# A change to a kernel

A Trainium2 kernel in raw Bass. Each change is traced through the code before it is run; then its result is given, and at the end why.

## The inputs

From the reference program:

~~~python
D_MODEL = 2048
BATCH = 1
SEQ = 256
DEPTH = 1
CHUNK = 64
QBLOCK = 128
EPS = 1e-6
MLA_HEADS = 8
MLA_NOPE = 128
MLA_ROPE = 64
MLA_V = 128
MLA_QK = MLA_NOPE + MLA_ROPE
Q_LORA = 512
KV_LORA = 256
ROPE_THETA = 10000.0
DSA_HEADS = 8
DSA_HD = 128
IDX_HEADS = 16
IDX_HD = 64
DSA_TOPK = 256
REL_BUCKETS = 32
REL_MAX_DIST = 128
PEER_HEADS = 8
PEER_NKEYS = 128
PEER_EXPERTS = PEER_NKEYS * PEER_NKEYS
PEER_DKEY = 256
PEER_TOPK = 16
MIX_WIDTH = MLA_HEADS * MLA_V + DSA_HEADS * DSA_HD
IN_SPLITS = (Q_LORA, KV_LORA, MLA_ROPE,
             DSA_HEADS * DSA_HD, DSA_HEADS * DSA_HD, DSA_HEADS * DSA_HD,
             IDX_HEADS * IDX_HD, IDX_HD, IDX_HEADS)
IN_WIDTH = sum(IN_SPLITS)
IN_OFFSETS = tuple(int(o) for o in np.cumsum(IN_SPLITS)[:-1])
kernel_name = "hybrid_mla_dsa_peer_block"
_drawn_inputs = setup_inputs
def setup_inputs(seed: int = 0) -> dict:
    key = jax.random.key(seed)
    ks = jax.random.split(key, 20)
    f32 = jnp.float32
    def nrm(k, shape, scale):
        return jax.random.normal(k, shape, f32) * scale
    def gain(k, shape):
        return 1.0 + 0.01 * jax.random.normal(k, shape, f32)
    return {
        "x": nrm(ks[0], (BATCH, SEQ, D_MODEL), 1.0),
        "g_attn": gain(ks[1], (DEPTH, D_MODEL)),
        "w_in": nrm(ks[2], (DEPTH, D_MODEL, IN_WIDTH), D_MODEL ** -0.5),
        "g_cq": gain(ks[3], (DEPTH, Q_LORA)),
        "g_ckv": gain(ks[4], (DEPTH, KV_LORA)),
        "w_uq": nrm(ks[5], (DEPTH, Q_LORA, MLA_HEADS * MLA_QK), Q_LORA ** -0.5),
        "w_ukv": nrm(ks[6], (DEPTH, KV_LORA, MLA_HEADS * (MLA_NOPE + MLA_V)), KV_LORA ** -0.5),
        "g_mla_q": gain(ks[7], (DEPTH, MLA_QK)),
        "g_mla_k": gain(ks[8], (DEPTH, MLA_QK)),
        "g_dsa_q": gain(ks[9], (DEPTH, DSA_HD)),
        "g_dsa_k": gain(ks[10], (DEPTH, DSA_HD)),
        "rel_bias": nrm(ks[11], (REL_BUCKETS, DSA_HEADS), 0.5),
        "w_o": nrm(ks[12], (DEPTH, MIX_WIDTH, D_MODEL), MIX_WIDTH ** -0.5),
        "g_ffn": gain(ks[13], (DEPTH, D_MODEL)),
        "w_pq": nrm(ks[14], (DEPTH, D_MODEL, PEER_HEADS * PEER_DKEY), D_MODEL ** -0.5),
        "sub_keys": nrm(ks[15], (DEPTH, PEER_HEADS, 2, PEER_NKEYS, PEER_DKEY // 2), (PEER_DKEY // 2) ** -0.5),
        "u_tab": nrm(ks[16], (DEPTH, PEER_EXPERTS, D_MODEL), D_MODEL ** -0.5),
        "v_tab": nrm(ks[17], (DEPTH, PEER_EXPERTS, D_MODEL), PEER_HEADS ** -0.5),
    }
def setup_inputs(seed=0):
    import zlib
    import numpy as np
    out = dict(_drawn_inputs(seed))
    spreads = {}
    factors = {'g_cq': 8.0,
     'g_ckv': 7.848,
     'g_mla_q': 8.0,
     'g_mla_k': 8.0,
     'g_dsa_q': 41.918,
     'g_dsa_k': 42.111,
     'g_ffn': 24.16,
     'rel_bias': 6.302}
    for name, (base, spread) in spreads.items():
        noise = np.random.default_rng([zlib.crc32(name.encode()), seed]).standard_normal(out[name].shape)
        drawn = base * np.exp(spread * noise) if base else spread * noise
        out[name] = __import__('jax').numpy.asarray(drawn.astype(out[name].dtype))
    for name, factor in factors.items():
        out[name] = (out[name] * factor).astype(out[name].dtype)
    return out
~~~

## The kernel

This version passes the check below. Parts that the changes do not touch are left out, as marked.

~~~python
import math
from contextlib import ExitStack
import concourse.bass as bass
import numpy as np
from concourse import mybir
def build_block(nc, io):
    F32 = mybir.dt.float32
    F32R = mybir.dt.float32r
    U32 = mybir.dt.uint32
    ALU = mybir.AluOpType
    ACT = mybir.ActivationFunctionType
    AX = mybir.AxisListType.X
    ds = bass.ds
    P = 128
    SEQ, D = io["x"].shape
    TT = SEQ // P
    KD = D // P
    IN_W = io["w_in"].shape[1]
    QL, CKV, ROPE = 512, 256, 64
    NH, NOPE, HD = 8, 128, 128
# ... lines 21 to 23 left out
    TOPK, NKEY = 16, 128
# ... lines 25 to 34 left out
    UNIT = 1024
    SKEW = 16
    PIECE = UNIT // 2
    NRAW, NPART = 4, 4
    N_IN = -(-IN_W // 512)
    LAST_W = IN_W - 512 * (N_IN - 1)
    U_IN, U_WO, U_PQ = 8 * N_IN, 8 * (D // 512), 2 * 16
    NX = 4
    XW = D // NX
    B_IN = 0
    B_WO = B_IN + U_IN
    B_PQ = B_WO + U_WO
    B_U = B_PQ + U_PQ
    SHARE = 4
    N_SP = P - P // SHARE
    N_DN = SEQ - N_SP
    NRING, NROW = 4, 5
    N_PICK = NH * TOPK
    N_OWN = N_PICK * N_SP // P
    N_TURN = N_PICK - N_OWN
# ... lines 55 to 57 left out
    with ExitStack() as ctx:
        def sb(name, shape, dt=F32):
            return ctx.enter_context(nc.sbuf_tensor(name, shape, dt))
        def sem(name):
            return ctx.enter_context(nc.semaphore(name))
        with ExitStack() as split_ctx:
            def split_sb(name, shape):
                return split_ctx.enter_context(nc.sbuf_tensor(name, shape, F32R))
            hT_hi = split_sb("hT_hi", [P, KD, SEQ])
            hT_lo = split_sb("hT_lo", [P, KD, SEQ])
            whi = [split_sb(f"w_hi{i}", [P, PIECE]) for i in range(NPART)]
            wlo = [split_sb(f"w_lo{i}", [P, PIECE]) for i in range(NPART)]
        late = sb("late", [P, 2 * KD * SEQ + 2 * NPART * PIECE])
        acts = sb("acts", [P, NKEY * SEQ])
        raw_all = sb("raw", [P, NRAW * UNIT])
        raw = [raw_all[:, UNIT * i:UNIT * i + UNIT] for i in range(NRAW)]
        ident = sb("ident", [P, P])
# ... lines 75 to 79 left out
        early = sb("early", [P, 1536])
        stat = sb("stat", [P, 288])
        junk = sb("junk", [P, 192], mybir.dt.bfloat16)
        ps = ctx.enter_context(nc.psum_tensor("ps", [P, 8, 512], F32))
# ... lines 84 to 94 left out
        def region(at, n):
            return acts[:, at:at + n]
# ... lines 97 to 127 left out
        x2 = [region(A_X2 + D * b, D) for b in range(TT)]
        x2n = [region(D * b, D) for b in range(TT)]
        A_QR = TT * D
        qr = region(A_QR, 16 * SEQ).rearrange("p (c t) -> p c t", c=16)
        A_SUBK = A_X2 + TT * D
        subk = region(A_SUBK, 16 * NKEY).rearrange("p (c n) -> p c n", c=16)
        A_HF = NKEY * N_DN
        A_HS = A_HF + KD * N_DN
        A_ACC = A_HS + 2 * D
        A_ROW = A_ACC + D
        assert A_ROW + D <= NKEY * SEQ
        hF = region(A_HF, KD * N_DN).rearrange("p (k t) -> p k t", k=KD)
        hs = [region(A_HS + D * i, D) for i in range(2)]
        acc = region(A_ACC, D)
        acc_copy = region(A_HF, D)
        lent = hs[1]
        lenders, helpers = [slice(i, P, SHARE) for i in range(SHARE - 1)], slice(SHARE - 1, P, SHARE)
        row = [region(A_ROW, D)] + [late[:, (2 + i) * D:(3 + i) * D] for i in range(4)]
        ring = [raw_all[:, 2 * UNIT * i:2 * UNIT * i + 2 * UNIT] for i in range(2)] + [late[:, 2 * UNIT * i:2 * UNIT * i + 2 * UNIT] for i in range(2)]
        idx = sel[:, 0:N_PICK].bitcast(U32)
        w_sp = sel[:, N_PICK:2 * N_PICK]
# ... lines 149 to 166 stand in the diff
        o_rest = [acts[0:P, 26 * N_DN:26 * N_DN + D], acts[0:N_DN - P, 26 * N_DN + D:26 * N_DN + 2 * D]]
        outT = region(52 * N_DN, KD * N_DN).rearrange("p (k t) -> p k t", k=KD)
        assert 2 * D <= 26 * N_DN
        ss_x, rs_x = stat[:, 0:2], stat[:, 2:4]
        ss_c, rs_c = stat[:, 4:8], stat[:, 8:12]
# ... lines 172 to 179 left out
        raw_ready = [sem(f"raw_ready{i}") for i in range(NRAW)]
        hi_done, lo_done, piece_used = sem("hi_done"), sem("lo_done"), sem("piece_used")
# ... lines 182 to 185 left out
        x_back, subk_in, x2_done, x2_stored, x2_back = sem("x_back"), sem("subk_in"), sem("x2_done"), sem("x2_stored"), sem("x2_back")
# ... lines 187 to 194 left out
        qr_done, score_mm, score_done = sem("qr_done"), sem("score_mm"), sem("score_done")
        head_step, slot_ready, cexp_done, slot_done = sem("head_step"), sem("slot_ready"), sem("cexp_done"), sem("slot_done")
        slotT_mm, slotT_done, ones_set, applied = sem("slotT_mm"), sem("slotT_done"), sem("ones_set"), sem("applied")
# ... lines 198 to 200 left out
        unit_used, row_used = sem("unit_used"), sem("row_used")
        hF_done, gain_row_in, hs_ready, idx_ready = sem("hF_done"), sem("gain_row_in"), sem("hs_ready"), sem("idx_ready")
        hs_in, idx_in, gsp_in, mask_set, acc_set, turn_kept = sem("hs_in"), sem("idx_in"), sem("gsp_in"), sem("mask_set"), sem("acc_set"), sem("turn_kept")
        lent_in, acc_sum = sem("lent_in"), sem("acc_sum")
        gsp_ready, a_done, w_ready, acc_in = sem("gsp_ready"), sem("a_done"), sem("w_ready"), sem("acc_in")
# ... lines 206 to 233 left out
        for b, slot_no in ((0, 26), (1, 28)):
# ... lines 235 to 246 left out
        SELECT_AT = 38
# ... lines 248 to 260 left out
        def side_bank(x):
            return 4 + x % 4
        NT = 6
        def norm_bank(k):
# ... lines 265 to 270 stand in the diff
            return FIRST_G + 2 * g
        def pair_bank(p):
            return (p + 4) % 8
        block = ctx.enter_context(nc.Block())
        def width(n):
            return LAST_W if isinstance(n, int) and n == N_IN - 1 else 512
        @block.sync
        def _(sp):
            def load(u, j, src):
                if not (isinstance(u, int) and u < NRAW):
                    sp.wait_ge(lo_done, u * 2 - 2 * (NRAW - 1))
                dst = raw[j % NRAW][:, 0:src.free_size()]
                if len(src.shape) == 3:
                    dst = dst.rearrange("p (k n) -> p k n", k=src.shape[1])
                sp.dma_start(dst, src).then_inc(raw_ready[j % NRAW], 16)
            win = io["w_in"].rearrange("(k p) n -> p k n", p=P)
            for n in range(8):
                k = slice(2 * n, 2 * n + 2)
# ... lines 289 to 292 left out
            sp.dma_start(ident[:, :], io["ident"]).then_inc(const_in, 16)
# ... lines 294 to 340 left out
            for n in range(4):
                sp.wait_ge(out_ready, 4 * n + 4)
                cols = slice(n * 512, n * 512 + 512)
# ... lines 344 to 349 left out
        def _(pool):
            pool.dma_start(acts[0:32, A_BIAS:A_BIAS + 512], io["bucket_hot"]).then_inc(hot_in, 16)
            pool.dma_start(acts[0:32, A_BIAS + 512:A_BIAS + 520], io["rel_bias"]).then_inc(hot_in, 16)
            pool.dma_start(iota[:, :], io["iota"]).then_inc(mask_in, 16)
            pool.dma_start(early[:, 1280:1408], io["rope_tab"]).then_inc(mask_in, 16)
            pool.dma_start(early[:, 512:1024], io["chunk_mask"]).then_inc(mask_in, 16)
            pool.dma_start(early[:, 1408:1536], io["rope_gain"].to_broadcast([P, 128])).then_inc(mask_in, 16)
            x_cols, x_rows = acts[:, 0:TT * D].rearrange("p (b d) -> p b d", b=TT), io["x"].rearrange("(b p) d -> p b d", p=P)
            for n in range(NX):
                pool.wait_ge(piece_used, 2 * n + 2)
                cols = slice(n * XW, n * XW + XW)
                pool.dma_start(x_cols[:, :, cols], x_rows[:, :, cols]).then_inc(x_in[n], 16)
            for i in range(6):
                pool.wait_ge(piece_used, 10 + 4 * i)
# ... lines 364 to 366 left out
            pool.wait_ge(piece_used, 48)
            pool.dma_start(io["bias_scratch"], acts[0:8, A_VEC:A_VEC + 512].unsqueeze(1).to_broadcast([8, SKEW, 512])).then_inc(vec_out, 16)
            pool.wait_ge(vec_out, 16)
            for b in range(TT):
                for p in range(0, P, SKEW):
                    first = SEQ - 1 - b * P - p
                    src = bass.AP(io["bias_scratch"].tensor, first, [[511, SKEW], [512 * SKEW, NH], [1, SEQ]])
                    pool.dma_start(bias[b][p:p + SKEW], src).then_inc(bias_in, 16)
            pool.wait_ge(logit_mm, 8)
            pool.dma_start(acts[:, A_X2:A_X2 + TT * D].rearrange("p (b d) -> p b d", b=TT), io["x"].rearrange("(b p) d -> p b d", p=P)).then_inc(x_back, 16)
            pool.wait_ge(ylo_done, 8)
            pool.dma_start(subk, io["sub_keys"]).then_inc(subk_in, 16)
            pool.dma_start(row[0], io["g_row"].to_broadcast([P, D])).then_inc(gain_row_in, 16)
            pool.wait_ge(x2_done, 16)
# ... lines 381 to 425 stand in the diff
        def _(act):
            links = [0]
            def link(*ins):
                for i in ins:
# ... lines 430 to 432 left out
            def split_hi(u, j, w=PIECE):
                act.wait_ge(raw_ready[j % NRAW], (u - j % NRAW) * (16 // NRAW) + 16)
                for half in range(2):
                    if not (isinstance(u, int) and 2 * u + half < NPART):
                        act.wait_ge(piece_used, u * 2 + (half + 1 - NPART))
                    nc.scalar.activation(whi[(2 * j + half) % NPART][:, 0:w], raw[j % NRAW][:, half * w:half * w + w], ACT.Copy).then_inc(hi_done, 1)
            def norm_square(nth, xs, junk_to, b, n):
# ... lines 440 to 443 left out
                cols = slice(n * XW, n * XW + XW)
                nc.scalar.activation(junk_to[b][:, cols], xs[b][:, cols], ACT.Square, accum_out=ss_part[:, b, n:n + 1]).then_inc(x_sq, 1)
            def norm_root(nth):
                act.wait_ge(x_sum, nth + 1)
                nc.scalar.activation(rs_x, ss_x, ACT.Sqrt, bias=eps[:, :], scale=1.0 / D).then_inc(x_root, 1)
# ... lines 449 to 472 left out
            def exps(j):
                S = P * (JOBS[j][2] + 1)
# ... lines 475 to 480 left out
            def probT_out(j):
                S = P * (JOBS[j][2] + 1)
# ... lines 483 to 507 left out
            for s in range(SLOTS):
# ... lines 509 to 548 left out
                for c in range(2 * (s - 1 - DOTS_AT), 2 * (s - 1 - DOTS_AT) + 2):
                    if 0 <= c < DOTS:
                        S = P * (c // (IH // 2) + 1)
# ... lines 552 to 561 left out
                for j, at in enumerate(JOB_AT):
                    if s == at + 2:
                        exps(j)
                for j, at in enumerate(JOB_AT):
                    if s == at + 3:
                        probT_out(j)
                for j, at in enumerate(JOB_AT):
                    if s == at + 4:
                        y_out(j)
            for i in range(4):
                for j in range(4):
                    split_hi(B_WO + 16 + 4 * i + j, j)
                if i:
                    for b in range(TT):
                        norm_square(1, x2, x2n, b, i - 1)
            split_hi(B_PQ, 0)
            nc.scalar.activation(table_warm, eps[:, :], ACT.Sqrt)
            split_hi(B_PQ + 1, 1)
            for b in range(TT):
                norm_square(1, x2, x2n, b, NX - 1)
# ... lines 582 to 607 stand in the diff
                dst = acts_c[c]
                if c >= FIRST_G:
                    dst = gelu_buf[c % 2]
                    if c >= FIRST_G + 2:
                        act.wait_ge(applied, c - FIRST_G - 1)
                nc.scalar.activation(dst, ps[:, c % 4, 0:N_DN], ACT.Gelu).then_inc(gelu_done, 1)
            def hot_scale(g):
                act.wait_ge(hot_eq, g + 1)
                for k in range(4):
                    nc.scalar.activation(hot0[:, k, :], hot0[:, k, :], ACT.Copy, scale=slotT[:, 2, 4 * g + k:4 * g + k + 1]).then_inc(hot_done, 1)
            scale_after = {group_chunk(g) - 1: g for g in range(N_GRP)}
            def odd_unit(c):
                act.wait_ge(unit_used, c + 1 - NRING)
                src = io["u_tab"] if c < NKEY else io["v_tab"]
                act.dma_start(ring[c % NRING], src[c % NKEY * P:c % NKEY * P + P, :]).then_inc(unit_in[c % NRING], 16)
            for c in range(NKEY):
                gelu(c)
                if c % 2:
                    odd_unit(c + NRING)
                if c == FIRST_G - 1:
                    act.wait_ge(slot_ready, TT * NH)
# ... lines 629 to 639 stand in the diff
                                     ACT.Copy).then_inc(outT_done, 1)
        @block.vector
        def _(dve):
            links = [0]
            V = nc.vector
            def link(*ins):
                for i in ins:
                    i.then_inc(dve_chain, 1)
                links[0] += len(ins)
# ... lines 649 to 658 stand in the diff
            def norm_reciprocal(nth):
                dve.wait_ge(x_root, nth + 1)
                V.reciprocal(rs_x, rs_x).then_inc(rs_ready, 1)
            def norm_lo(nth, gain, k):
                dve.wait_ge(hThi_done, nth * KD + k + 1)
                V.scalar_tensor_tensor(hT_lo[:, k, :], norm_chunk(nth, k), gains[:, gain + k:gain + k + 1],
                                       hT_hi[:, k, :].bitcast(F32), ALU.mult, ALU.subtract).then_inc(hTlo_done, 1)
# ... lines 666 to 668 left out
            for u in range(16):
                split_lo(u, u)
                for k in range(2 * u + 2, min(2 * u + 4, KD)):
                    norm_lo(0, G_ATTN, k)
                if u == 9:
                    dve.wait_ge(vec_mm, 1)
                    V.tensor_copy(acts[0:8, A_VEC:A_VEC + 512], ps[0:8, 7, :]).then_inc(vec_ready, 1)
# ... lines 676 to 682 left out
            half = ROPE // 2
# ... lines 684 to 706 left out
            def score_keys(c):
                b, pr = c // (IH // 2), c % (IH // 2)
                S = P * (b + 1)
                acc = work[b][:, 0:S]
# ... lines 711 to 729 left out
            def logits(j):
                g, pr, b = JOBS[j]
                S = P * (b + 1)
# ... lines 733 to 736 left out
                for hh in range(2):
                    h = 2 * pr + hh
                    add = bias[b][:, h, 0:S] if g else chunk_mask[:, b, 0:S]
# ... lines 740 to 743 left out
            def normalise(j):
                S = P * (JOBS[j][2] + 1)
# ... lines 746 to 757 left out
            def residual(i):
# ... lines 759 to 764 left out
                for b in range(TT):
                    cols = x2[b][:, n * 512:n * 512 + 512]
                    V.tensor_tensor(cols, ps[:, 2 * (i % 2) + b, :], cols, ALU.add).then_inc(x2_done, 1)
            for s in range(SLOTS):
# ... lines 769 to 812 left out
                turn = s - SELECT_AT
# ... lines 814 to 819 left out
                if 0 <= turn - 4 * TT < TT:
                    b = turn - 4 * TT
                    S = P * (b + 1)
# ... lines 823 to 830 left out
                if s in (ROOT2_AT, ROOT2_AT + 1):
                    b = s - ROOT2_AT
                    kd = proj[b][:, O_KD:O_VD].rearrange("p (h d) -> p h d", h=NH)
                    V.tensor_tensor(kd, kd, per_head(b, 3, HD), ALU.mult).then_inc(tok_ready, 1)
# ... lines 835 to 845 left out
            for i in range(4):
                for j in range(4):
                    split_lo(B_WO + 16 + 4 * i + j, j)
                    if j == 1:
                        residual(3 + i)
            split_lo(B_PQ, 0)
            residual(7)
            split_lo(B_PQ + 1, 1)
# ... lines 854 to 856 left out
            for b in range(TT):
                V.tensor_scalar(diag[b], ident[:, :], rs_x[:, b:b + 1], None, ALU.mult).then_inc(diag_done, 1)
# ... lines 859 to 861 left out
            for j in range(2, 4):
                split_lo(B_PQ + j, j)
                for k in range(8 * (j - 2), 8 * (j - 2) + 8, 4):
                    n0 = P // SHARE
# ... lines 866 to 909 stand in the diff
                for n in range(rows_done[0], rows_done[0] + count):
                    dve.wait_ge(row_in[n % NROW], 16 * (n // NROW + 1))
                    if n < N_OWN:
                        turn = n // N_TURN
                        if n % N_TURN == 0:
                            dve.wait_ge(hs_in, 32 if turn < 2 else 48)
                        V.scalar_tensor_tensor(row[n % NROW], row[n % NROW], 1.0, hs[turn % 2], ALU.mult, ALU.mult,
                                               accum_out=a_sel[:, n:n + 1]).then_inc(row_used, 1)
                    else:
# ... lines 919 to 933 stand in the diff
                    dve.wait_ge(gate_mm, g)
                for f, dst in ((1, hot1), (0, hot0)):
                    ins = V.tensor_tensor(dst, iota[:, :].unsqueeze(1).to_broadcast([P, 4, P]),
                                          slotT[:, f, 4 * g:4 * g + 4].unsqueeze(2).to_broadcast([P, 4, P]), ALU.is_equal)
                ins.then_inc(hot_eq, 1)
# ... lines 939 to 945 stand in the diff
                    dve.wait_ge(applied, applies_made[0])
                a = acts_e[:, :, 4 * g:4 * g + 4].rearrange("p e t -> p t e")
                V.tensor_tensor(a, a, ps[:, 4 + g % 2, :].rearrange("p (t e) -> p t e", t=4), ALU.mult).then_inc(gated, 1)
                gates_made[0] += 1
            def apply(c):
                dve.wait_ge(gelu_done, c + 1)
                if c == FIRST_G:
                    dve.wait_ge(ones_set, 1)
                if gates_made[0]:
                    dve.wait_ge(gated, gates_made[0])
                V.tensor_tensor(acts_c[c], acts_c[c], gelu_buf[c % 2], ALU.mult).then_inc(applied, 1)
                applies_made[0] += 1
            dve.wait_ge(cexp_done, 1)
            gates = slot[:, 2, :].rearrange("p (h j) -> p h j", j=TOPK)
            link(V.tensor_reduce(gate_sum[:, 0, :], gates, AX, ALU.add))
            link(V.reciprocal(gate_sum[:, 1, :], gate_sum[:, 0, :]))
            V.tensor_tensor(gates, gates, gate_sum[:, 1, :].unsqueeze(2).to_broadcast([P, TT * NH, TOPK]), ALU.mult).then_inc(slot_done, 1)
            dve.wait_ge(slot_done, 1)
            V.tensor_copy(w_sp, slot[:, 2, 0:N_PICK]).then_inc(gsp_ready, 1)
# ... lines 965 to 967 left out
            dve.wait_ge(slotT_mm, TT)
            n0 = P // SHARE
            V.tensor_copy(slotT[:, :, 0:n0], ps[:, 6, 0:384].rearrange("p (f t) -> p f t", f=3)[:, :, helpers]).then_inc(slotT_done, 1)
            V.tensor_copy(slotT[:, :, n0:N_DN], ps[:, 7, 0:384].rearrange("p (f t) -> p f t", f=3)).then_inc(slotT_done, 1)
# ... lines 972 to 974 left out
            next_row()
# ... lines 976 to 978 left out
            next_row()
            gate(1)
            g = 2
            for c in range(FIRST_G + 4, NKEY):
                if c % 2 == 0:
                    hots(g)
                else:
                    gate(g)
                    g += 1
# ... lines 988 to 1008 stand in the diff
                    V.tensor_copy(acc_copy, acc).then_inc(turn_kept, 1)
                    dve.wait_ge(turn_kept, turn + 1)
                    V.tensor_scalar(acc, acc, own_row, None, ALU.mult).then_inc(acc_set, 1)
                    dve.wait_ge(acc_set, turn + 2)
            dve.wait_ge(lent_in, 48)
            V.tensor_tensor(acc, acc, lent, ALU.add).then_inc(acc_sum, 1)
            dve.wait_ge(x2_back, 32)
            for p in range(KD // 2):
                dve.wait_ge(outT_mm, p + 1)
                cols = slice(256 * p, 256 * p + 256)
                for part in range(2):
                    rows = x_rest[part].shape[0]
                    V.tensor_tensor(o_rest[part][:, cols], ps[0:rows, pair_bank(p), 256 * part:256 * part + 256], x_rest[part][:, cols], ALU.add).then_inc(out_ready, 1)
        @block.tensor
        def _(pe):
            mm = nc.tensor.matmul
# ... lines 1025 to 1030 left out
            def tall_unit(u, j, k0, par, w, start, stop):
                for kk in range(2):
                    k, part = k0 + kk, (2 * j + kk) % NPART
                    pe.wait_ge(lo_done, u * 2 + (kk + 1))
# ... lines 1035 to 1056 left out
            def indexer_dots(c):
                b, pr = c // (IH // 2), c % (IH // 2)
                S = P * (b + 1)
# ... lines 1060 to 1065 left out
            def products(j):
                g, pr, b = JOBS[j]
                S = P * (b + 1)
# ... lines 1069 to 1113 left out
            for s in range(SLOTS):
# ... lines 1115 to 1158 left out
                for j, at in enumerate(JOB_AT):
                    if s == at + 3:
                        values(j)
            pe.wait_ge(ylo_done, 8)
            with pe.Fori(0, 2) as i:
                for par in range(2):
                    pe.wait_ge(x2_done, i * 4 + (2 * par + 6))
                    for j in range(4):
                        tall_unit(i * 8 + (B_WO + 16 + 4 * par + j), j, NH + 2 * j, par, 512, j == 0, j == 3)
# ... lines 1168 to 1170 left out
            def wide_piece(i, base, j, c):
                pe.wait_ge(lo_done, i * 8 + (2 * base + j + 1))
                for kk in range(4):
                    k = 4 * (j % 4) + kk
                    w = slice(kk * P, kk * P + P)
                    out = ps[:, c, 0:SEQ]
                    mm(out, whi[j % NPART][:, w], hT_hi[:, k, :], start=k == 0, stop=False)
# ... lines 1178 to 1214 stand in the diff
                ins.then_inc(unit_used, 1)
            def slot_transposes():
                pe.wait_ge(slot_done, 1)
                for b in range(TT):
                    for f in range(3):
                        ins = nc.tensor.transpose(ps[:, 6 + b, f * P:f * P + P], slot[:, f, b * P:b * P + P], ident[:, :])
                    ins.then_inc(slotT_mm, 1)
            def gate_group(g, par, first):
                if not first:
                    pe.wait_ge(gated, g - 1)
                pe.wait_ge(hot_done, g * 4 + 4)
                for k in range(4):
                    ins = mm(ps[:, 4 + par, k * P:k * P + P], hot1[:, k, :], hot0[:, k, :], start=True, stop=True)
# ... lines 1228 to 1231 left out
            with pe.Fori(1, FG) as i:
# ... lines 1233 to 1246 left out
            def out_transposes(p):
                pe.wait_ge(outT_done, p + 1)
                for part, t0, rows in ((0, N_DN - P, P), (1, 0, N_DN - P)):
                    for k in range(2):
                        at = 256 * part + P * k
                        ins = nc.tensor.transpose(ps[0:rows, pair_bank(p), at:at + P], outT[:, 2 * p + k, t0:t0 + rows], ident[:, :])
                ins.then_inc(outT_mm, 1)
            def v_chunk(i, q, first=False, last=False):
                pe.wait_ge(unit_in[q], i * 16 + (16 * NKEY // NRING + 16))
                for k in range(KD):
                    if first and k == 8:
                        pe.wait_ge(gelu_done, NKEY)
                    at = N_DN * (k % 2)
# ... lines 1260 to 1284 left out
def shape_constants(seq):
    half, chunk, tiles = 32, 64, seq // 128
    pos = np.arange(seq)
    freqs = np.float32(10000.0) ** (np.float32(-2.0) * np.arange(half, dtype=np.float32) / np.float32(2 * half))
    ang = pos.astype(np.float32)[:, None] * freqs[None, :]
    rope = np.stack([np.cos(ang), np.sin(ang)]).reshape(2, tiles, 128, half).transpose(2, 0, 1, 3).reshape(128, -1)
    mask = np.where(pos[None, :] // chunk <= pos[:, None] // chunk, 0.0, -1.0e30)
    mask = mask.reshape(tiles, 128, seq).transpose(1, 0, 2).reshape(128, -1)
    distance = np.arange(512) - (seq - 1)
    hot = np.arange(32)[:, None] == t5_bucket_of_distance(distance)[None, :]
    made = {
        "ident": np.eye(128), "iota": np.tile(np.arange(128), (128, 1)), "eps": np.full((128, 1), 1e-6),
# ... lines 1297 to 1299 left out
def kernel(**inputs):
    import concourse.bacc as _bacc
    from concourse import mybir as _mybir
    from concourse.bass_utils import run_bass_kernel_spmd as _run
# ... lines 1304 to 1309 stand in the diff
        "gains": np.concatenate([columns(a["g_attn"]), columns(a["g_ffn"]), columns(a["g_cq"]), columns(a["g_ckv"]),
# ... lines 1311 to 1319 stand in the diff
    f32 = _mybir.dt.float32
    io = {n[3:]: nc.dram_tensor(n, v.shape, _mybir.dt.from_np(v.dtype), kind="ExternalInput").ap() for n, v in arrays.items()}
    io["out"] = nc.dram_tensor("out_0", (seq, d), f32, kind="ExternalOutput").ap()
    io["x2_scratch"] = nc.dram_tensor("x2_scratch", (seq, d), f32, kind="Internal").ap()
    io["bias_scratch"] = nc.dram_tensor("bias_scratch", (8, 16, 512), f32, kind="Internal").ap()
    build_block(nc, io)
    r = _run(nc, [arrays], core_ids=[0])
    return r.results[0]["out_0"].reshape(1, seq, d)
~~~

## The check

Each version is built for the chip and then run in the instruction-level simulator with its race detector on. The run must end, and the outputs must be finite and agree with the reference within bounds. A version can fail by a data race, a semaphore race, a deadlock, NaN or inf, wrong values, a read of memory that it has not written, or a refusal by the build. The simulator fills memory that was never written with NaN and refuses most reads of bytes that still belong to an earlier tile.

## Change 1, to the kernel above

~~~diff
--- before.py
+++ after.py
@@ -149,18 +149,19 @@
         a_sel = sel[:, 2 * N_PICK:2 * N_PICK + N_OWN]
         own_row, help_count = sel[:, 2 * N_PICK + N_OWN:2 * N_PICK + N_OWN + 1], sel[:, 2 * N_PICK + N_OWN + 1:2 * N_PICK + N_OWN + 2]
         A_SCORE = NKEY * N_DN - TT * 2048
-        A_TK = A_SCORE - 2560
+        A_TK = A_ROW + D
+        assert A_TK + 1504 <= NKEY * SEQ
         A_ONES = FIRST_G * N_DN
         score = [region(A_SCORE + 2048 * b, 2048).rearrange("p (c n) -> p c n", c=16) for b in range(TT)]
         A_SLOT = A_TK
         slot = region(A_SLOT, 3 * SEQ).rearrange("p (f s) -> p f s", f=3)
         h_score = region(A_TK + 768, 256).rearrange("p (f n) -> p f n", f=2)
         cand = region(A_TK + 1024, 256)
-        pick = region(A_TK + 1280, 512).rearrange("p (f k j) -> p f k j", f=2, k=TOPK)
-        pair16 = lambda at: region(A_TK + 1792 + at, 32).rearrange("p (f j) -> p f j", f=2)
+        pick = early[:, 512:1024].rearrange("p (f k j) -> p f k j", f=2, k=TOPK)
+        pair16 = lambda at: region(A_TK + 1280 + at, 32).rearrange("p (f j) -> p f j", f=2)
         top_v, top_iu, top_i, c_digit_u, c_digit = pair16(0), pair16(32).bitcast(U32), pair16(64), pair16(96).bitcast(U32), pair16(128)
-        c_v, c_iu = region(A_TK + 1952, 16), region(A_TK + 1968, 16).bitcast(U32)
-        gate_sum = region(A_TK + 1984, 32).rearrange("p (f j) -> p f j", f=2)
+        c_v, c_iu = region(A_TK + 1440, 16), region(A_TK + 1456, 16).bitcast(U32)
+        gate_sum = region(A_TK + 1472, 32).rearrange("p (f j) -> p f j", f=2)
         acts_c = [region(N_DN * c, N_DN) for c in range(NKEY)]
         acts_e = region(0, NKEY * N_DN).rearrange("p (e t) -> p e t", t=N_DN)
         x_rest = [acts[0:P, 0:D], acts[0:N_DN - P, D:2 * D]]
@@ -265,6 +266,8 @@
             return 2 + k % NT
         def norm_chunk(nth, k):
             return ps[:, norm_bank(k), 0:SEQ] if nth else xT[:, k, :]
+        HEAD_ORDER = [(h + 6) % NH for h in range(NH)]
+        N_AHEAD = 3
         def group_chunk(g):
             if g < 2:
                 return FIRST_G + 2 + g
@@ -381,45 +384,50 @@
             pool.dma_start(io["x2_scratch"].rearrange("(b p) d -> p b d", p=P), acts[:, A_X2:A_X2 + TT * D].rearrange("p (b d) -> p b d", b=TT)).then_inc(x2_stored, 16)
             pool.wait_ge(x2_stored, 16)
             def gather(n):
+                if n == 0:
+                    pool.wait_ge(hs_ready, 2)
+                if n == 1:
+                    pool.wait_ge(piece_used, 2 * B_U)
                 table = io["u_rows"] if n < N_OWN else io["v_tab"]
                 k = n % N_OWN
                 if n >= NROW:
                     pool.wait_ge(row_used, n + 1 - NROW)
                 pool.indirect_dma_start(row[n % NROW], None, table, bass.IndirectOffsetOnAxis(ap=idx[:, k:k + 1], axis=0)).then_inc(row_in[n % NROW], 16)
+            def lend_picks(h):
+                pool.wait_ge(idx_ready, N_AHEAD + h)
+                at = N_OWN + TOPK * (h % 2)
+                pool.dma_start(idx[helpers, TOPK * h:TOPK * h + TOPK], idx[lenders[h // 2], at:at + TOPK]).then_inc(idx_in, 16)
+                pool.wait_ge(idx_in, 16 * (h + 1))
+            def gathers(first, end):
+                for n in range(first, end):
+                    if n < N_OWN and n % TOPK == 0:
+                        lend_picks(n // TOPK)
+                    gather(n)
             pool.dma_start(acc, io["x2_scratch"][0:P, :]).then_inc(acc_in, 16)
+            gathers(0, 1)
             pool.wait_ge(hs_ready, 2)
             for i in range(2):
                 pool.dma_start(hs[i][helpers, :], hs[i][lenders[i], :]).then_inc(hs_in, 16)
-            pool.wait_ge(score_done, 8)
-            pool.memset(region(A_ONES, A_TK - A_ONES), 1.0).then_inc(ones_set, 1)
+            gathers(1, NROW)
+            pool.wait_ge(score_done, 2 * NH)
+            pool.memset(region(A_ONES, A_SCORE - A_ONES), 1.0).then_inc(ones_set, 1)
+            gathers(NROW, NROW + 8)
             pool.wait_ge(slot_ready, NH)
             pool.memset(region(A_SCORE, 2048), 1.0).then_inc(ones_set, 1)
-            pool.wait_ge(idx_ready, 1)
-            for i, rows in enumerate(lenders):
-                pool.dma_start(idx[helpers, N_TURN * i:N_TURN * i + N_TURN], idx[rows, N_OWN:N_PICK]).then_inc(idx_in, 16)
-            pool.wait_ge(idx_in, 48)
-            for n in range(NROW + 8):
-                gather(n)
+            gathers(NROW + 8, NROW + 24)
             pool.wait_ge(slot_ready, 2 * NH)
             pool.memset(region(A_SCORE + 2048, 2048), 1.0).then_inc(ones_set, 1)
-            for n in range(NROW + 8, NROW + 16):
-                gather(n)
+            gathers(NROW + 24, NROW + 31)
             pool.wait_ge(gsp_ready, 1)
             for i, rows in enumerate(lenders):
                 pool.dma_start(w_sp[helpers, N_TURN * i:N_TURN * i + N_TURN], w_sp[rows, N_OWN:N_PICK]).then_inc(gsp_in, 16)
-            pool.wait_ge(slotT_mm, TT)
-            pool.memset(region(A_TK, 2560), 1.0).then_inc(ones_set, 1)
-            for n in range(NROW + 16, N_TURN + NROW - 1):
-                gather(n)
             pool.wait_ge(row_used, N_TURN)
             pool.dma_start(hs[0][helpers, :], hs[0][lenders[2], :]).then_inc(hs_in, 16)
-            for n in range(N_TURN + NROW - 1, N_OWN + N_TURN + NROW - 1):
-                gather(n)
+            gathers(N_TURN + NROW - 1, N_OWN + N_TURN + NROW - 1)
             for i in range(2):
                 pool.wait_ge(turn_kept, i + 1)
                 pool.dma_start(lent[lenders[i], :], acc_copy[helpers, :]).then_inc(lent_in, 16)
-                for n in range(N_OWN + (i + 1) * N_TURN + NROW - 1, min(N_OWN + (i + 2) * N_TURN + NROW - 1, 2 * N_OWN)):
-                    gather(n)
+                gathers(N_OWN + (i + 1) * N_TURN + NROW - 1, min(N_OWN + (i + 2) * N_TURN + NROW - 1, 2 * N_OWN))
             pool.wait_ge(row_used, 2 * N_OWN)
             pool.dma_start(lent[lenders[2], :], acc[helpers, :]).then_inc(lent_in, 16)
         @block.scalar
@@ -582,26 +590,23 @@
             norm_root(1)
             for k in range(KD):
                 norm_hi(1, G_FFN, k)
-            def chunk_pair(i, base, out):
-                for j in range(4):
-                    split_hi(i * 4 + (base + j), j)
-                    if j == 1 and not (isinstance(i, int) and i == 0):
-                        out(i * 2 - 1, 1)
-                    if j == 3:
-                        out(i * 2, 0)
-            def queries_out(c, par):
-                act.wait_ge(piece_used, c * 4 + (2 * B_PQ + 4))
-                nc.scalar.activation(acts[:, ds(c * SEQ + A_QR, SEQ)], ps[:, par, 0:SEQ], ACT.Copy).then_inc(qr_done, 1)
-            for j in range(2, 4):
-                split_hi(B_PQ + j, j)
-            queries_out(0, 0)
-            with act.Fori(1, U_PQ // 4) as i:
-                chunk_pair(i, B_PQ, queries_out)
-            queries_out(15, 1)
-            for g in range(8):
-                q, b = g // TT, g % TT
-                act.wait_ge(score_mm, g + 1)
-                nc.scalar.activation(score[b][:, 4 * q:4 * q + 4, :], ps[:, 2 + g % 4, :].rearrange("p (c n) -> p c n", c=4), ACT.Copy).then_inc(score_done, 1)
+            def queries_out(c):
+                act.wait_ge(piece_used, 2 * B_PQ + 4 * c + 4)
+                nc.scalar.activation(qr[:, c, :], ps[:, c % 2, 0:SEQ], ACT.Copy).then_inc(qr_done, 1)
+            def scores_out(hp):
+                for b in range(TT):
+                    g = TT * hp + b
+                    act.wait_ge(score_mm, g + 1)
+                    nc.scalar.activation(score[b][:, 2 * hp:2 * hp + 2, :], ps[:, 2 + g % 4, 0:2 * P].rearrange("p (c n) -> p c n", c=2),
+                                         ACT.Copy).then_inc(score_done, 1)
+            for u in range(2, U_PQ):
+                split_hi(B_PQ + u, u)
+                if u % 2 and u >= 3:
+                    queries_out((u - 3) // 2)
+                if u >= 7 and u % 4 == 3:
+                    scores_out((u - 7) // 4)
+            queries_out(15)
+            scores_out(NH - 1)
             act.wait_ge(x2_stored, 16)
             def gelu(c):
                 act.wait_ge(unit_used, c + 1)
@@ -629,11 +634,11 @@
                     nc.scalar.activation(slot[:, 2, :], slot[:, 2, :], ACT.Exp).then_inc(cexp_done, 1)
                 if c in scale_after:
                     hot_scale(scale_after[c])
+                if c == NKEY - 8:
+                    act.wait_ge(row_used, N_OWN)
+                    nc.scalar.activation(a_sel, a_sel, ACT.Gelu).then_inc(a_done, 1)
             for c in range(NKEY + 1, 2 * NKEY - NRING, 2):
                 odd_unit(c + NRING)
-                if c == NKEY + 3:
-                    act.wait_ge(row_used, N_OWN)
-                    nc.scalar.activation(a_sel, a_sel, ACT.Gelu).then_inc(a_done, 1)
             for p in range(KD // 2):
                 act.wait_ge(pair_mm, p + 1)
                 nc.scalar.activation(outT[:, 2 * p:2 * p + 2, :], ps[:, pair_bank(p), 0:2 * N_DN].rearrange("p (k t) -> p k t", k=2),
@@ -649,10 +654,12 @@
                 dve.wait_ge(dve_chain, links[0])
             def split_lo(u, j, w=PIECE):
                 for half in range(2):
-                    dve.wait_ge(hi_done, u * 2 + (half + 1))
-                    slot_no = (2 * j + half) % NPART
-                    V.tensor_tensor(wlo[slot_no][:, 0:w], raw[j % NRAW][:, half * w:half * w + w], whi[slot_no][:, 0:w].bitcast(F32),
-                                    ALU.subtract).then_inc(lo_done, 1)
+                    split_lo_half(u, j, half, w)
+            def split_lo_half(u, j, half, w=PIECE):
+                dve.wait_ge(hi_done, u * 2 + (half + 1))
+                slot_no = (2 * j + half) % NPART
+                V.tensor_tensor(wlo[slot_no][:, 0:w], raw[j % NRAW][:, half * w:half * w + w], whi[slot_no][:, 0:w].bitcast(F32),
+                                ALU.subtract).then_inc(lo_done, 1)
             def norm_sum(nth):
                 dve.wait_ge(x_sq, 2 * NX * (nth + 1))
                 V.tensor_reduce(ss_x, ss_part, AX, ALU.add).then_inc(x_sum, 1)
@@ -866,44 +873,53 @@
                     V.tensor_tensor(hF[:, k:k + 4, 0:n0], hT_hi[:, k:k + 4, helpers].bitcast(F32), hT_lo[:, k:k + 4, helpers].bitcast(F32), ALU.add)
                     V.tensor_tensor(hF[:, k:k + 4, n0:N_DN], hT_hi[:, k:k + 4, P:SEQ].bitcast(F32), hT_lo[:, k:k + 4, P:SEQ].bitcast(F32),
                                     ALU.add).then_inc(hF_done, 1)
-            with dve.Fori(1, U_PQ // 4) as i:
-                for j in range(4):
-                    split_lo(i * 4 + (B_PQ + j), j)
-            dve.wait_ge(gain_row_in, 16)
-            for i in range(2):
-                V.scalar_tensor_tensor(hs[i], x2[0], rs_x[:, 0:1], row[0], ALU.mult, ALU.mult).then_inc(hs_ready, 1)
-            V.tensor_reduce(help_count, ident[:, helpers], AX, ALU.add).then_inc(mask_set, 1)
-            dve.wait_ge(mask_set, 1)
-            V.tensor_scalar(own_row, help_count, -1.0, 1.0, ALU.mult, ALU.add).then_inc(mask_set, 1)
+            for u in range(4, 8):
+                split_lo(B_PQ + u, u)
             steps = [0]
             def step(*ins):
                 ins[-1].then_inc(head_step, 1)
                 steps[0] += 1
                 dve.wait_ge(head_step, steps[0])
-            def top_k(i):
+            def top_k(b, hp, between=lambda: None):
+                i, to = NH * b + hp, TOPK * (NH * b + HEAD_ORDER[hp])
+                dve.wait_ge(score_done, TT * hp + b + 1)
                 halves = [h_score[:, f, :] for f in range(2)]
                 step(V.tensor_copy(h_score, region(A_SCORE + 256 * i, 256).rearrange("p (f n) -> p f n", f=2)))
+                between()
                 step(*[V.max(top_v[:, f, 0:8], halves[f]) for f in range(2)])
+                between()
                 step(*[V.max_index(top_iu[:, f, 0:8], top_v[:, f, 0:8], halves[f]) for f in range(2)],
                      *[V.match_replace(halves[f], top_v[:, f, 0:8], halves[f], REMOVED) for f in range(2)])
+                between()
                 step(*[V.max(top_v[:, f, 8:16], halves[f]) for f in range(2)])
+                between()
                 step(*[V.max_index(top_iu[:, f, 8:16], top_v[:, f, 8:16], halves[f]) for f in range(2)])
+                between()
                 step(V.tensor_copy(top_i, top_iu),
                      V.tensor_tensor(cand.rearrange("p (i j) -> p i j", i=TOPK), top_v[:, 0, :].unsqueeze(2).to_broadcast([P, TOPK, TOPK]),
                                      top_v[:, 1, :].unsqueeze(1).to_broadcast([P, TOPK, TOPK]), ALU.add))
+                between()
                 step(V.max(c_v[:, 0:8], cand))
+                between()
                 step(V.max_index(c_iu[:, 0:8], c_v[:, 0:8], cand), V.match_replace(cand, c_v[:, 0:8], cand, REMOVED))
+                between()
                 step(V.max(c_v[:, 8:16], cand))
+                between()
                 step(V.max_index(c_iu[:, 8:16], c_v[:, 8:16], cand))
+                between()
                 step(V.tensor_scalar(c_digit_u[:, 0, :], c_iu, 4, None, ALU.logical_shift_right),
                      V.tensor_scalar(c_digit_u[:, 1, :], c_iu, 15, None, ALU.bitwise_and))
+                between()
                 step(V.tensor_copy(c_digit, c_digit_u))
+                between()
                 step(V.tensor_tensor(pick, c_digit.unsqueeze(3).to_broadcast([P, 2, TOPK, TOPK]),
                                      iota[:, 0:TOPK].unsqueeze(1).unsqueeze(1).to_broadcast([P, 2, TOPK, TOPK]), ALU.is_equal))
+                between()
                 step(V.tensor_tensor(pick, pick, top_i.unsqueeze(2).to_broadcast([P, 2, TOPK, TOPK]), ALU.mult))
+                between()
                 for f in range(2):
-                    V.tensor_reduce(slot[:, f, TOPK * i:TOPK * i + TOPK], pick[:, f], AX, ALU.add)
-                V.tensor_scalar(slot[:, 2, TOPK * i:TOPK * i + TOPK], c_v, c_v[:, 0:1], None, ALU.subtract).then_inc(slot_ready, 1)
+                    V.tensor_reduce(slot[:, f, to:to + TOPK], pick[:, f], AX, ALU.add)
+                V.tensor_scalar(slot[:, 2, to:to + TOPK], c_v, c_v[:, 0:1], None, ALU.subtract).then_inc(slot_ready, 1)
                 dve.wait_ge(slot_ready, i + 1)
             rows_done = [0]
             def next_row(count=1):
@@ -919,15 +935,36 @@
                         dve.wait_ge(row_used, n)
                         V.scalar_tensor_tensor(acc, row[n % NROW], w_sp[:, n - N_OWN:n - N_OWN + 1], acc, ALU.mult, ALU.add).then_inc(row_used, 1)
                     rows_done[0] += 1
-            dve.wait_ge(score_done, 8)
-            dve.wait_ge(x2_stored, 16)
-            for i in range(NH):
-                top_k(i)
-            V.scalar_tensor_tensor(idx, slot[:, 0, 0:N_PICK], float(NKEY), slot[:, 1, 0:N_PICK], ALU.mult, ALU.add).then_inc(idx_ready, 1)
+            lo_halves = [2 * 8]
+            def weights_low():
+                if lo_halves[0] < 2 * U_PQ:
+                    split_lo_half(B_PQ + lo_halves[0] // 2, lo_halves[0] // 2, lo_halves[0] % 2)
+                    lo_halves[0] += 1
+            def row_numbers(hp):
+                h = HEAD_ORDER[hp]
+                cols = slice(TOPK * h, TOPK * h + TOPK)
+                V.scalar_tensor_tensor(idx[:, cols], slot[:, 0, cols], float(NKEY), slot[:, 1, cols], ALU.mult, ALU.add).then_inc(idx_ready, 1)
+            for hp in range(N_AHEAD):
+                top_k(0, hp, weights_low)
+                row_numbers(hp)
+                weights_low()
+                weights_low()
+            while lo_halves[0] < 2 * U_PQ:
+                weights_low()
+            dve.wait_ge(gain_row_in, 16)
+            for i in range(2):
+                V.scalar_tensor_tensor(hs[i], x2[0], rs_x[:, 0:1], row[0], ALU.mult, ALU.mult).then_inc(hs_ready, 1)
+            V.tensor_reduce(help_count, ident[:, helpers], AX, ALU.add).then_inc(mask_set, 1)
+            dve.wait_ge(mask_set, 1)
+            V.tensor_scalar(own_row, help_count, -1.0, 1.0, ALU.mult, ALU.add).then_inc(mask_set, 1)
             dve.wait_ge(hs_ready, 2)
-            for i in range(NH, TT * NH):
-                top_k(i)
-                next_row(1 + i % 2)
+            for hp in range(N_AHEAD, NH):
+                top_k(0, hp)
+                row_numbers(hp)
+                next_row(2)
+            for hp in range(NH):
+                top_k(1, hp)
+                next_row(2)
             next_row(6)
             def hots(g):
                 if g:
@@ -939,7 +976,7 @@
             gates_made, applies_made = [0], [0]
             def gate(g):
                 if g == 0:
-                    dve.wait_ge(ones_set, 4)
+                    dve.wait_ge(ones_set, 3)
                     dve.wait_ge(gelu_done, FIRST_G)
                 dve.wait_ge(gate_mm, g + 1)
                 if applies_made[0]:
@@ -988,21 +1025,24 @@
                 apply(c - 1)
                 if rows_done[0] < N_OWN:
                     next_row()
+                if c == NKEY - 6:
+                    assert rows_done[0] == N_OWN
+                    dve.wait_ge(a_done, 1)
+                    dve.wait_ge(gsp_in, 48)
+                    V.tensor_tensor(w_sp[:, 0:N_OWN], a_sel, w_sp[:, 0:N_OWN], ALU.mult).then_inc(w_ready, 1)
+                    dve.wait_ge(acc_in, 16)
+                    dve.wait_ge(mask_set, 2)
+                    V.tensor_scalar(acc, acc, own_row, None, ALU.mult).then_inc(acc_set, 1)
+                    dve.wait_ge(w_ready, 1)
+                    dve.wait_ge(acc_set, 1)
+                if c > NKEY - 6:
+                    next_row()
             assert g == N_GRP
             apply(NKEY - 1)
-            next_row(N_OWN - rows_done[0])
-            dve.wait_ge(a_done, 1)
-            dve.wait_ge(gsp_in, 48)
-            V.tensor_tensor(w_sp[:, 0:N_OWN], a_sel, w_sp[:, 0:N_OWN], ALU.mult).then_inc(w_ready, 1)
-            dve.wait_ge(acc_in, 16)
-            dve.wait_ge(mask_set, 2)
-            V.tensor_scalar(acc, acc, own_row, None, ALU.mult).then_inc(acc_set, 1)
-            dve.wait_ge(w_ready, 1)
-            dve.wait_ge(acc_set, 1)
-            dve.wait_ge(unit_used, NKEY)
             for turn in range(3):
-                next_row(N_TURN)
+                next_row(N_OWN + (turn + 1) * N_TURN - rows_done[0])
                 if turn < 2:
+                    dve.wait_ge(unit_used, NKEY)
                     dve.wait_ge(row_used, N_OWN + (turn + 1) * N_TURN)
                     if turn:
                         dve.wait_ge(lent_in, 16 * turn)
@@ -1178,37 +1218,39 @@
                     mm(out, whi[j % NPART][:, w], hT_lo[:, k, :], start=False, stop=False)
                     ins = mm(out, wlo[j % NPART][:, w], hT_hi[:, k, :], start=False, stop=k == KD - 1)
                 ins.then_inc(piece_used, 1)
-            def wide_pair(i, base, out_done, before=lambda piece: None):
-                for c in range(2):
-                    if not (isinstance(i, int) and i == 0):
-                        pe.wait_ge(out_done, i * 2 + (c - 1))
-                    for j in range(4):
-                        before(4 * c + j)
-                        wide_piece(i, base, 4 * c + j, c)
             def rest_of_norm(piece):
                 for k in range(NT + 4 * piece, min(NT + 4 * piece + 4, KD)):
                     norm_transpose(k)
                 if piece < 4:
                     pe.wait_ge(hTlo_done, KD + 4 * piece + 4)
-            wide_pair(0, B_PQ, qr_done, rest_of_norm)
-            with pe.Fori(1, U_PQ // 4) as i:
-                wide_pair(i, B_PQ, qr_done)
-            pe.wait_ge(subk_in, 16)
-            for g in range(8):
-                q, b = g // TT, g % TT
-                pe.wait_ge(qr_done, 4 * q + 4)
-                if g >= 4:
-                    pe.wait_ge(score_done, g - 3)
-                for i in range(4):
-                    c = 4 * q + i
-                    ins = mm(ps[:, 2 + g % 4, i * P:i * P + P], qr[:, c, b * P:b * P + P], subk[:, c, :], start=True, stop=True)
-                ins.then_inc(score_mm, 1)
+            def head_scores(hp):
+                pe.wait_ge(qr_done, 2 * hp + 2)
+                for b in range(TT):
+                    g = TT * hp + b
+                    if g >= 4:
+                        pe.wait_ge(score_done, g - 3)
+                    for i in range(2):
+                        c = 2 * hp + i
+                        ins = mm(ps[:, 2 + g % 4, i * P:i * P + P], qr[:, c, b * P:b * P + P], subk[:, c, :], start=True, stop=True)
+                    ins.then_inc(score_mm, 1)
+            for c in range(16):
+                if c >= 2:
+                    pe.wait_ge(qr_done, c - 1)
+                for j in range(4):
+                    if c < 2:
+                        rest_of_norm(4 * c + j)
+                    wide_piece(c // 2, B_PQ, 4 * (c % 2) + j, c % 2)
+                if c == 2:
+                    pe.wait_ge(subk_in, 16)
+                if c >= 2 and c % 2 == 0:
+                    head_scores(c // 2 - 1)
+            head_scores(NH - 1)
             pe.wait_ge(hF_done, 4)
             def u_chunk(i, q):
                 if not (isinstance(i, int) and i == 0):
                     pe.wait_ge(gelu_done, i * 4 + (q - 3))
                 elif q == 2:
-                    pe.wait_ge(score_done, 8)
+                    pe.wait_ge(score_done, 2 * NH)
                 pe.wait_ge(unit_in[q], i * 16 + 16)
                 for k in range(KD):
                     ins = mm(ps[:, q, 0:N_DN], ring[q][:, k * P:k * P + P], hF[:, k, :], start=k == 0, stop=k == KD - 1)
@@ -1304,6 +1346,7 @@
     a = {n: np.asarray(v) for n, v in inputs.items()}
     seq, d = a["x"].shape[1:]
     columns = lambda g: g.reshape(-1, 128).T
+    by_head = [(c + 12) % 16 for c in range(16)]
     sent = {
         "x": a["x"][0], "w_in": a["w_in"][0], "w_uq": a["w_uq"][0], "w_ukv": a["w_ukv"][0], "w_o": a["w_o"][0],
         "rel_bias": a["rel_bias"], "v_tab": a["v_tab"][0], "u_rows": a["u_tab"][0], "g_row": a["g_ffn"],
@@ -1311,9 +1354,9 @@
                                  columns(a["g_mla_q"][:, 0:128]), columns(a["g_mla_k"][:, 0:128]), columns(a["g_dsa_q"]), columns(a["g_dsa_k"])], axis=1),
         "rope_gain": np.concatenate([a["g_mla_q"][:, 128:], a["g_mla_k"][:, 128:]], axis=1),
         "xT": a["x"][0].reshape(seq, -1, 128).transpose(2, 1, 0),
-        "w_pq": a["w_pq"][0].reshape(2, 8, 128, 16, 128).transpose(3, 0, 2, 1, 4).reshape(-1, 1024),
+        "w_pq": a["w_pq"][0].reshape(2, 8, 128, 16, 128).transpose(3, 0, 2, 1, 4)[by_head].reshape(-1, 1024),
         "u_tab": a["u_tab"][0].reshape(128, 128, 16, 128).transpose(0, 3, 2, 1).reshape(-1, 2048),
-        "sub_keys": a["sub_keys"][0].reshape(16, 128, 128).transpose(2, 0, 1),
+        "sub_keys": a["sub_keys"][0].reshape(16, 128, 128)[by_head].transpose(2, 0, 1),
     }
     arrays = {f"in_{n}": np.ascontiguousarray(v) for n, v in {**sent, **shape_constants(seq)}.items()}
     nc = _bacc.Bacc("TRN2", target_bir_lowering=False, num_devices=1)
~~~

### Trace

1. Hunks in order.
 - Layout: `A_TK = A_ROW + D`, `pick` moves to `early[:, 512:1024]`, the small tiles shift down by 512.
 - `HEAD_ORDER`, `N_AHEAD = 3`.
 - Pool: picks are lent per head, gathers start earlier, the memset of `A_TK` is gone.
 - ACT: queries and scores are unrolled, two score chunks per bank in banks 2..5, 16 `score_done`; `a_sel` Gelu moves to `c == NKEY - 8`.
 - DVE: `split_lo_half`, `top_k(b, hp, between)`, `row_numbers`, a new row schedule, weights multiplied at `c == NKEY - 6`.
 - PE: `head_scores` between query chunks.
 - Host: `by_head` on `w_pq` and `sub_keys`.

2. Layout numbers. N_DN = 160, N_OWN = 96, N_TURN = 32. `A_HF` = 20480, `A_HS` = 23040, `A_ACC` = 27136, `A_ROW` = 29184, `A_TK` = 31232. `A_TK + 1504` = 32736, within 32768. Inside: slot 0..768, h_score ..1024, cand ..1280, pair16 tiles 1280..1440, c_v ..1456, c_iu ..1472, gate_sum ..1504. No two overlap, and row[0] ends exactly at 31232. `A_SCORE` = 16384..20480 is unchanged.

3. Does the dropped `dve.wait_ge(x2_stored, 16)` expose x2? The old scratch at 13824 could meet x2 or subk. The printed definition of `A_X2` is left out. However, x2 plus subk occupy 6144 contiguous columns that the old code used alongside qr, score, hF, hs and row[0], with no wait separating them. Only 8192..16384 has room for that block, so 31232 upward is clear of both.

4. `pick` over the chunk mask. The printed reader is `add = ... chunk_mask[:, b, 0:S]` in `logits`, on DVE, long before. Before the first pick, `split_lo(B_PQ + 7)` needs `hi_done`, whose ACT producer waited for 12 query pieces, so PE has passed attention and all norm transposes too. Later aliases of `early` are left out; nothing printed places a live tile there.

5. Head order. `HEAD_ORDER` is 6,7,0,1,2,3,4,5. `by_head[0]` = 12, which is head 6 half 0, for both `w_pq` and `sub_keys`; position hp is therefore head (hp+6)%8. Scores land at `2 * hp`, read at `A_SCORE + 256 * i` with i = 8b+hp, and written to slot column `16 * (8b + HEAD_ORDER[hp])`. Consistent. `slot_ready` waits i+1 run 1..16 in program order.

6. Lending. Old: columns 32i..32i+32 came from lender i, columns 96..128. New: head h takes from `lenders[h // 2]` at 96 + 16·(h%2): the same map. Head h is done at idx_ready = h+3, exactly `N_AHEAD + h`, and heads 6 and 7 are counts 1 and 2. h = 5 needs 8, the total. Each lend waits `16 * (h + 1)` before its gather, with one DMA in flight on that semaphore.

7. Can ACT, PE and DVE lock in the query loop? ACT u=3 runs queries_out(0) (4 pieces), u=5 queries_out(1) (8), u=7 queries_out(2) (12) and scores_out(0). PE chunk 2 needs qr_done 1, then head_scores(0) needs qr_done 2, supplied at u=5. Middle: u=15 scores_out(2) needs head_scores(2), after chunk 6, with low halves through unit 13. DVE in top_k(0,0) produces 14 halves inside plus 2 after, units 8..15; `hi_done` for unit 15 comes before scores_out(2) in ACT order and needs only 28 pieces. top_k(0,1) waits score_done 3 from u=11, top_k(0,2) waits 5 from u=15. Three heads give 48 halves: 16+48 = 64. Last: u=31 handles queries 14 and scores 6, then queries 15 and scores 7; chunk 15 needs qr_done 14 from u=31. No cycle.

8. PSUM. Chunk c overwrites bank c%2 only after `qr_done >= c - 1`. Score g reuses its bank after `score_done >= g - 3`. Norm banks 2..7 were read by ACT and DVE, but PE waited `hTlo_done` for all 16 chunks at piece 3, before head_scores(0). Each score matmul is `start=True, stop=True` on disjoint columns, so the Trainium skill's bank-wide clearing of has_written harms nothing. u_chunk q=2 waits `2 * NH` = 16 before bank 2, and banks 4 and 5 come later in PE order.

9. Rows versus aliases. Row[0] holds the gain until hs; gather 0 waits hs_ready 2. Rows 1..4 cover late columns 4096..12288, hence hT_lo, whi and wlo. Gather 1 waits `piece_used, 2 * B_U`: 64 query pieces equal 2·U_PQ, so every matmul has read them. DVE's reads of hT precede its later lo increments, which those pieces waited on; later gathers follow in Pool program order.

10. Pool against DVE. Rows 0..4 are gathered, then the score_done 16 wait, which depends on no further DVE work. DVE uses two rows per head from hp=3: 10 in b=0, 26 after b=1, 32 after `next_row(6)`. Gather 12 needs row_used 8 (hp=6); slot_ready 8 comes after. Gather 28 needs 24, reached at (1,6), before slot_ready 16. Gather 35 needs 31. Ranges join: 36, 132, 164, 192. Closed.

11. Ones. `hots` starting at FIRST_G+4 with 38 pairs left gives FIRST_G = 48, A_ONES = 7680, touching the last qr columns, x2 and subk. The memset follows x2_stored, hs_ready 2 and `score_done, 2 * NH`, so all their reads are over. The two score memsets wait slot_ready 8 and 16. Three increments match `ones_set, 3`; acts_c ends at 20480, so the slot area needs no ones.

12. Weights moved earlier. Two single rows bring 34, then c=52..113 reaches 96, satisfying the assertion at c=122 if the left-out lines hold no other call. ACT at c=120 waits row_used 96; gelu(120) already needs applied 71, which is DVE beyond c=118. DVE at 122 waits a_done, gsp_in 48, acc_in and mask_set 2 before touching acc, then w_ready and acc_set before row 96 adds to it.

13. Does acc_copy overwrite hF early, now that `unit_used, NKEY` moved? It sits under `if turn < 2`, ahead of `V.tensor_copy(acc_copy, acc)`, while next_row writes only rows, a_sel or acc. The U chunks are thus finished before hF is overwritten.

14. Same-engine hazards: each top_k step still ends in a head_step wait, and the interleaved halves touch only wlo, raw and whi. A wlo slot is free because ACT waited piece_used before refilling the matching whi slot.

15. No fault is found in the printed code. The riskiest access is the early gather into late memory that aliases hT and the weight pieces, closed by `pool.wait_ge(piece_used, 2 * B_U)`; the residual doubt is the left-out aliases of `early`. A pass is forecast.

Verdict before the run: it passes the check (chance of passing: 87 in 100).

### Result

The version passed the check. It also gave the right result on a Trainium2 chip.

## Why change 1 passed

A near version failed with a data race:

~~~text
RaceCondition: Single-core race (core 0)
WRITE(late) without proper synchronization with prior op READ(hT_lo) which is PE instruction #2463, but this WRITE is only synchronized with PE instructions through #2457. The current op is SDMA packets on SWDGE queue 0 (qPoolDynamic) engines 0,1,2,3,4,5,6,7,8,9,10,11,12,13,14,15 (#42 on engine 0).
Prior Instruction I-9460 :  PE Matmult out=[dt.float32@ps_set+512:[[4096, 128], [1, 256]]] in=[dt.float32r@hT_lo_set:[[4096, 128], [1, 256]], dt.float32r@w_hi0_set:[[512, 128], [1, 128]]] start_tensor_calc=False stop_tensor_calc=False tile_size=(128, 128) tile_position=(0, 0) 
[cut]
~~~

From that version to this one:

~~~diff
--- before.py
+++ after.py
@@ -387,4 +387,6 @@
                 if n == 0:
                     pool.wait_ge(hs_ready, 2)
+                if n == 1:
+                    pool.wait_ge(piece_used, 2 * B_U)
                 table = io["u_rows"] if n < N_OWN else io["v_tab"]
                 k = n % N_OWN
~~~

The most fragile access is `gather(1)` into `row[1]`, which is `late` columns 4096 to 6144. `late` overlays the split tensors: `hT_lo` fills 4096 to 8192, and `whi` and `wlo` run on to 12288. The code keeps it right with `pool.wait_ge(piece_used, 2 * B_U)`: all 64 query pieces are then finished, and later gathers follow in Pool order.

The near version lacked only that wait. `hs_ready` follows the last `split_lo_half`, whose `hi_done` came from ACT. ACT's last `split_hi` waits only `u * 2 + (half + 1 - NPART)`, which is 60 of the 64 query pieces. Chunk 15's four pieces stay unordered.

The message fits: the write to `late` is ordered with PE only through #2457, while #2463 reads `hT_lo` from its start with `w_hi0` into the second PSUM bank. Likely #2457 ends chunk 14, four `head_scores(6)` matmuls follow, and #2463 is the second matmul of chunk 15. The message names no gather; `row[1]` is likely, as it covers the start of `hT_lo`. The deciding rule, from code and message, is that a wait that only proves the weight pieces made, like `hs_ready` here, does not cover PE's last reads of `hT_lo`. The chip's right result is for the passing version; the near version on a chip is not run.

The trace in hindsight. The forecast was right. Step 9 decided it, and step 15 named the same access and line. One false detail stands in step 7: "chunk 15 needs qr_done 14 from u=31". The fourteenth `qr_done` comes from `queries_out(13)`, at u=29, since (29-3)/2 = 13; u=31 supplies the fifteenth. The no-cycle conclusion stands. The other counts hold on recount: 14 `between()` calls, 64 halves, `N_AHEAD + h`, the ranges to 192, and 27 rows left in turn 0. Steps 3 and 4 leaned on the left-out `A_X2` and aliases of `early`, and step 12 on left-out `next_row` calls; the pass settles those doubts for this version.

To carry over. When a gather is moved earlier into memory overlaid on matmul operands, count how many PE pieces its waits really cover. A chain through the engine that refills the weight slots can fall short by the slots' depth.
